# A change to a kernel

A Trainium2 kernel in Tile. Each change is traced through the code before it is run; then its result is given, and at the end why.

## The inputs

From the reference program:

~~~python
D_MODEL = 2048
BATCH = 1
SEQ = 512
DEPTH = 1
D_MIX = D_MODEL
D_CONV = D_MIX // 2
CONV_WIDTH = 3
N_HEADS = 8
HEAD_DIM = 128
D_ATTN = N_HEADS * HEAD_DIM
N_KV_HEADS = 2
GQA_GROUP = N_HEADS // N_KV_HEADS
D_KV = N_KV_HEADS * HEAD_DIM
N_BRANCH = 3
CMP_LEN = 32
CMP_STRIDE = 16
CMP_HIDDEN = 256
SLC_LEN = 64
N_SLC = 16
WINDOW = 512
Q_BLOCK = 128
ROPE_THETA = 10000.0
D_FF = 4 * D_MODEL
EPS = 1e-6
FORCE_BONUS = 1e4
D_IN = 3 * D_CONV + D_ATTN + 2 * N_BRANCH * D_KV + N_BRANCH * N_HEADS
kernel_name = "hybrid_shortconv_nsa_adaln_block"
_drawn_inputs = setup_inputs
def setup_inputs(seed: int = 0) -> dict:
    key = jax.random.key(seed)
    ks = jax.random.split(key, 24)
    f32 = jnp.float32
    def nrm(k, shape, s):
        return jax.random.normal(k, shape, f32) * s
    L = DEPTH
    return {
        "x": nrm(ks[0], (BATCH, SEQ, D_MODEL), 1.0),
        "c": nrm(ks[1], (BATCH, D_MODEL), 1.0),
        "w_ada": nrm(ks[2], (L, D_MODEL, 6 * D_MODEL), 0.5 * D_MODEL ** -0.5),
        "b_ada": nrm(ks[3], (L, 6 * D_MODEL), 0.02),
        "norm1_g": 1.0 + nrm(ks[4], (L, D_MODEL), 0.02),
        "w_in": nrm(ks[5], (L, D_MODEL, D_IN), D_MODEL ** -0.5),
        "conv_w": nrm(ks[6], (L, CONV_WIDTH, D_CONV), CONV_WIDTH ** -0.5),
        "conv_b": nrm(ks[7], (L, D_CONV), 0.02),
        "cmp_pe_k": nrm(ks[8], (L, CMP_LEN, HEAD_DIM), 0.1),
        "cmp_pe_v": nrm(ks[9], (L, CMP_LEN, HEAD_DIM), 0.1),
        "cmp_w1_k": nrm(ks[10], (L, CMP_LEN * HEAD_DIM, CMP_HIDDEN), (CMP_LEN * HEAD_DIM) ** -0.5),
        "cmp_w2_k": nrm(ks[11], (L, CMP_HIDDEN, HEAD_DIM), CMP_HIDDEN ** -0.5),
        "cmp_w1_v": nrm(ks[12], (L, CMP_LEN * HEAD_DIM, CMP_HIDDEN), (CMP_LEN * HEAD_DIM) ** -0.5),
        "cmp_w2_v": nrm(ks[13], (L, CMP_HIDDEN, HEAD_DIM), CMP_HIDDEN ** -0.5),
        "gnorm_conv_g": 1.0 + nrm(ks[14], (L, D_CONV), 0.02),
        "gnorm_attn_g": 1.0 + nrm(ks[15], (L, D_ATTN), 0.02),
        "w_out": nrm(ks[16], (L, D_MIX, D_MODEL), D_MIX ** -0.5),
        "norm2_g": 1.0 + nrm(ks[17], (L, D_MODEL), 0.02),
        "w_ff1": nrm(ks[18], (L, D_MODEL, D_FF), D_MODEL ** -0.5),
        "w_ff2": nrm(ks[19], (L, D_FF, D_MODEL), D_FF ** -0.5),
        "normf_g": 1.0 + nrm(ks[20], (D_MODEL,), 0.02),
    }
def setup_inputs(seed=0):
    import zlib
    import numpy as np
    out = dict(_drawn_inputs(seed))
    spreads = {}
    factors = {'norm1_g': 7.133,
     'conv_b': 191.53,
     'cmp_pe_k': 8.0,
     'cmp_pe_v': 13.234,
     'gnorm_conv_g': 112.316,
     'gnorm_attn_g': 109.901,
     'norm2_g': 18.091,
     'normf_g': 24.011}
    for name, (base, spread) in spreads.items():
        noise = np.random.default_rng([zlib.crc32(name.encode()), seed]).standard_normal(out[name].shape)
        drawn = base * np.exp(spread * noise) if base else spread * noise
        out[name] = __import__('jax').numpy.asarray(drawn.astype(out[name].dtype))
    for name, factor in factors.items():
        out[name] = (out[name] * factor).astype(out[name].dtype)
    return out
~~~

## The kernel

This version passes the check below. Parts that the changes do not touch are left out, as marked.

~~~python
import math
from itertools import cycle
from contextlib import ExitStack
import concourse.bass as bass
import concourse.tile as tile
from concourse import mybir
from concourse._compat import with_exitstack
F32 = mybir.dt.float32
F32R = mybir.dt.float32r
BF16 = mybir.dt.bfloat16
AF = mybir.ActivationFunctionType
OP = mybir.AluOpType
AX = mybir.AxisListType
P = 128
T = 512
D = 2048
NK = D // P
HD = 128
NG = 2
NR = 4
NQ = T // P
NCMP = (T - 32) // 16 + 1
EPS = 1e-6
NEG = -1e30
BIG = 3e38
SCALE = HD ** -0.5
BLOB = 1088
SLOT = 1024
WIDE = 1088
SHIFT = 16
VEC_W = 336 + 88
CST_W = 1281 - 1152 + 80
NMAIN = 29
NSIDE = 7
NWA = 8
NBANK = 6
NCV = 7
NU = 6
SLACK = 1.0
SOON = 10.0
STAND = 10.0
LATER = 1.3
BURST = 1.0
SPARE = 2.0
TABLE = 1.28
ROOM = 1.0
EARLIER = 30.0
NGATE = 10
KEEP = 0.0
V_BADA, V_N1, V_CW, V_CB, V_GC, V_GA, V_N2, V_NF, V_C, V_ID, V_END = \
    0, 96, 112, 136, 144, 152, 160, 176, 192, 208, 336
C_COS, C_SIN, C_MASK, C_CMASK, C_ROW, C_END = 0, 512, 1024, 1152, 1280, 1281
M_SH1, M_SC1, M_G1, M_SH2, M_SC2, M_G2 = range(6)
class Order:
    RATE, RUSH = 340e3, 365e3
# ... lines 56 to 58 left out
    def __init__(self, tc, tag, count, passes=1, pace=0.000456, rush=0.0, rate=RATE):
        self.tc, self.tag, self.count, self.passes = tc, tag, count, passes
        self.lane, self.kept, self.slack, self.wide, self.pace = 0, set(), 0.0, (0.11, 0.00182), pace
        self.rush, self.rate = rush, rate
        self.nodes, self.past, self.seen, self.rings = [], {}, {}, {}
        self.outer, self.loose, self.due, self.extra = set(), False, 0.0, 0.0
        for e in ("tensor", "vector", "scalar", "sync", "gpsimd"):
            setattr(self, e, Order.Engine(self, e, getattr(tc.nc, e)))
    class Engine:
        def __init__(self, order, name, real):
            self.order, self.name, self.real = order, name, real
        def __getattr__(self, op):
            def record(*args, **kw):
                self.order.record(self.name, op, getattr(self.real, op), args, kw)
            return record
# ... lines 74 to 87 left out
        for _, n in dims:
# ... lines 89 to 96 left out
    def meet(x, y):
        return any(a <= d and c <= b for a, b in x for c, d in y)
    @staticmethod
    def within(x, y):
        return all(any(c <= a and b <= d for c, d in y) for a, b in x)
    @staticmethod
    def width(ap):
        n = 1
        for _, c in list(ap.ap)[1:]:
            n *= c
        return n
# ... lines 108 to 135 left out
    def record(self, eng, op, real, args, kw):
# ... lines 137 to 150 left out
        for ap in outs + ins:
# ... lines 152 to 154 left out
            if name not in self.seen:
                self.seen[name] = []
                self.past[name] = []
                if ap.space != bass.MemoryType.DRAM and ap.tensor.tag == self.tag and name in read:
                    self.outer.add(name)
                elif ap.space != bass.MemoryType.DRAM and name not in read and name not in self.outer:
                    tag, bufs = ap.tensor.tag, ap.tensor.tag_meta.bufs
                    if tag == self.tag:
# ... lines 163 to 173 left out
        for ap in outs:
            name, at = Order.extent(ap)
            x.preds.update(i for i, w, to in self.past[name] if Order.meet(at, to))
            self.past[name] = [h for h in self.past[name] if not Order.within(h[2], at)]
            self.past[name].append((x.i, True, at))
        for ap in ins:
            name, at = Order.extent(ap)
# ... lines 181 to 186 left out
    def keep(self, tile):
        self.kept.add(tile.name)
    def emit(self):
# ... lines 190 to 213 left out
        for _, i in sorted(best[1]):
            ins = self.tc.keep_in_program_order(nodes[i].call())
            if nodes[i].born:
                if prev is not None:
                    self.tc.add_manual_dep(
# ... lines 219 to 222 left out
    def plan(self, ideal, t, fixed):
        nodes = self.nodes
        ends = {}
        for name, by in self.seen.items():
# ... lines 227 to 243 left out
        slots = sorted([0.0] * (self.count - len(self.outer)))
# ... lines 245 to 252 left out
        while len(out) < len(nodes):
            best = None
            for e in free:
# ... lines 256 to 259 left out
                for x, k, q in c:
                    at = max(free[e], x.ready + x.slack, wire - 2.0 if x.size else 0.0)
                    if x.born:
                        last = max(rank[n] for n in x.born)
                        if last >= len(given):
                            continue
                        at = max(at, given[last])
                    key = (at, k, x.late, x.i)
                    if best is None or key < best[0]:
# ... lines 269 to 296 left out
def hybrid_layer(ctx: ExitStack, tc: tile.TileContext, a, out):
    nc = tc.nc
    PSUM = bass.MemoryType.PSUM
    consts = ctx.enter_context(tc.tile_pool(name="consts", bufs=1))
    small = ctx.enter_context(tc.tile_pool(name="small", bufs=4))
    mainp = ctx.enter_context(tc.tile_pool(name="mainp", bufs=NMAIN))
    dram = ctx.enter_context(tc.tile_pool(name="dram", bufs=1, space=bass.MemoryType.DRAM))
    front = ExitStack()
    attc = front.enter_context(tc.tile_pool(name="attc", bufs=1))
    stage = front.enter_context(tc.tile_pool(name="stage", bufs=2))
    def slot(dtype=F32, name="m"):
        return mainp.tile([P, SLOT], dtype, name=name, tag="m")
    def pair(dtype=F32, name="m"):
        return slot(dtype, name)[:, :2 * T].rearrange("p (a b) -> p a b", a=2)
    proj = ExitStack()
    psp = proj.enter_context(tc.tile_pool(name="psp", bufs=8, space=PSUM))
    banks = cycle([psp.tile([P, T], F32, name="ps") for _ in range(8)])
    def bank():
        return next(banks)
    vec = consts.tile([P, VEC_W], F32, name="vec")[:, :V_END]
    eps = consts.tile([P, 1], F32, name="eps")
    ones = consts.tile([P, P], F32, name="ones")
    junk = small.tile([P, 1], F32, name="junk", bufs=1)
    fill = bank()
    def filler(engine, by=None):
        by = ones[:, None, :].to_broadcast([P, NQ, P]) if by is None else by
        cols = fill if len(by.shape) == 3 else fill[:, :by.shape[-1]]
        return engine.matmul(cols, ones, by, start=True, stop=True)
    tc.keep_in_program_order(nc.vector.memset(ones, 1.0))
    tc.keep_in_program_order(nc.vector.memset(eps, EPS))
    tc.keep_in_program_order(nc.scalar.activation(junk, eps, AF.Tanh))
    for _ in range(2):
# ... lines 329 to 332 left out
    ts = [small.tile([P, T], F32, name="t", tag="t", bufs=5) for _ in range(5)]
    scr, temps = ts[0].bitcast(BF16), cycle(ts[1:])
    accums = cycle([small.tile([P, T], F32, name="sacc", tag="acc2k", bufs=2) for _ in range(2)])
    kslc = [attc.tile([P, 2, 32 + T], F32R, name=f"kslc{g}") for g in range(NG)]
    vcmp = attc.tile([P, NG, 2, P], F32R, name="vcmp")
    causal = attc.tile([P, T], F32, name="causal")
    whl = [stage.tile([P, 2 * WIDE], F32R, name="wh") for _ in range(2)]
    whl = cycle([[t[:, :BLOB], t[:, WIDE:WIDE + BLOB]] for t in whl])
    wraw = cycle([stage.tile([P, WIDE], F32, name="raw", bufs=3)[:, :BLOB] for _ in range(3)])
    accs = cycle([small.tile([P, 2], F32, name="acc") for _ in range(4)])
    def temp(shape=(P, T), dtype=F32, name=None):
        t = next(temps)[:, :math.prod(shape[1:])].bitcast(dtype)
        if len(shape) == 4:
            return t.rearrange("p (a b c) -> p a b c", b=shape[2], c=shape[3])
        return t if len(shape) == 2 else t.rearrange("p (a b) -> p a b", b=shape[2])
    def accum(name=None):
        return next(accums)
    class lane:
        def __init__(self, n):
            self.n = n
        def __enter__(self):
            self.n, order.lane = order.lane, self.n
        def __exit__(self, *_):
            order.lane = self.n
    class wanted:
        def __enter__(self):
            order.due = SOON
        def __exit__(self, *_):
            order.due = 0.0
    class floating:
        def __enter__(self):
            order.loose = True
        def __exit__(self, *_):
            order.loose = False
# ... lines 367 to 379 left out
    def split(dst, src):
        nc.scalar.activation(dst[:, 0], src, AF.Copy)
        nc.vector.tensor_tensor(out=dst[:, 1], in0=src, in1=dst[:, 0].bitcast(F32), op=OP.subtract)
    def mm3(ps, lh, ll, rh, rl, start, stop, more=False):
        nc.tensor.matmul(ps, lh, rh, start=start, stop=False, skip_group_check=more)
        nc.tensor.matmul(ps, lh, rl, start=False, stop=False, skip_group_check=more)
        nc.tensor.matmul(ps, ll, rh, start=False, stop=stop, skip_group_check=more)
# ... lines 387 to 392 left out
    cst = attc.tile([P, CST_W], F32, name="cst")[:, :C_END - C_CMASK]
# ... lines 394 to 397 left out
    mod = consts.tile([P, 96], F32, name="mod")
    aff = consts.tile([P, 2 * NK], F32, name="aff")
    cs = [pair(name="cs") for _ in range(2)]
    csd = [dram.tile([P, 2, T], F32, name=f"csd{i}") for i in range(2)]
    half = small.tile([P, 72], F32, name="half", bufs=1)[:, :NK]
    nc.scalar.activation(half, vec[:, V_C:V_ID], AF.Tanh, scale=0.5)
    nc.vector.tensor_scalar(half, half, 1.0, 0.5, op0=OP.add, op1=OP.mult)
    sc = small.tile([P, NK], F32, name="sc", bufs=1)
    nc.vector.tensor_tensor(out=sc, in0=half, in1=vec[:, V_C:V_ID], op=OP.mult)
    nc.scalar.activation(junk, half[:, 0:1], AF.Sqrt)
    first_b = small.tile([P, NK], F32, name="bg", bufs=1)
# ... lines 409 to 412 left out
    def dot(w, i, acc):
        nc.vector.scalar_tensor_tensor(out=scr, in0=w, scalar=1.0, in1=cs[i].rearrange("p a b -> p (a b)"),
                                       op0=OP.mult, op1=OP.mult, accum_out=acc[i])
    late = attc.tile([P, 4, 2, NK], F32, name="late")
    LATE = {M_G1: 0, M_SC2: 1, M_SH2: 2}
    counted = dict.fromkeys(LATE, 0)
    def halves_of(n):
        which, k = divmod(n, NK)
        if which == M_G2:
            return [mod[:, m:m + 1] for m in (n, M_SC1 * NK + k)]
        if which not in LATE:
            acc = next(accs)
            return [acc[:, i:i + 1] for i in range(2)]
        return [late[:, LATE[which], i, k:k + 1] for i in range(2)]
# ... lines 427 to 461 left out
    def col(which, k):
        return mod[:, which * NK + k:which * NK + k + 1]
    def row_norm(bank, square, width, dst, t0=0, t1=NQ, slack=0.0, spread=0.0, table=None):
        total = bank()
        order.slack = slack
        for t in range(t0, t1):
            nc.tensor.matmul(total[:, t:t + 1], square[:, t * P:(t + 1) * P], ones[:, 0:1],
                             start=True, stop=True)
            order.slack = 0.0
        return row_bcast(bank, total[:, t0:t1], width, dst[:, t0 * P:t1 * P], spread, table)
    def row_bcast(bank, total, width, dst, spread=0.0, table=None):
        n = total.shape[-1]
        rs = small.tile([P, NQ], F32, name="rs")[:, :n]
# ... lines 475 to 483 left out
        for t in range(n):
            nc.tensor.matmul(ps[:, t * P:(t + 1) * P], rs[:, t:t + 1].to_broadcast([P, P]), ident,
                             start=True, stop=True)
            order.slack = 0.0
        if dst is not None:
            nc.scalar.activation(dst, ps[:, :n * P], AF.Copy)
        return ps
    def modulate(x, k, which, sh):
        t = temp(name="tmod")[:, :x.shape[-1]]
        nc.scalar.activation(t, x, AF.Identity, scale=aff[:, which * NK + k:which * NK + k + 1],
                                 bias=col(sh, k))
        return t
    def scale_col(which, k, sc, g, n=1):
        nc.vector.scalar_tensor_tensor(out=aff[:, which * NK + k:which * NK + k + n],
                                       in0=mod[:, sc * NK + k:sc * NK + k + n], scalar=1.0,
                                       in1=vec[:, g + k:g + k + n], op0=OP.add, op1=OP.mult)
    side = proj.enter_context(tc.tile_pool(name="side", bufs=NSIDE, reuse_waits="tile"))
    spreads = [bank() for _ in range(4)]
    lead = bank()
    def across(dst, cols, slack=0.0):
        order.slack = slack
        for t in range(cols.shape[-1]):
            nc.tensor.matmul(dst[:, t * P:(t + 1) * P], cols[:, t:t + 1].to_broadcast([P, P]), ident,
                             start=t == 0, stop=True, skip_group_check=True)
            order.slack = 0.0
    for i in range(2):
# ... lines 510 to 516 left out
    across(spreads[2], sc[:, 2 * NQ:3 * NQ])
    nc.tensor.matmul(lead[:, P:P + 1], row, ones[:, 0:1], start=True, stop=True)
    nc.scalar.activation(aff[:, 0:1], lead[:, P:P + 1], AF.Identity, scale=vec[:, V_N1:V_N1 + 1],
                         bias=first_b[:, 0:1])
# ... lines 521 to 531 left out
    sides = [side.tile([P, 2, T], F32R, name="h") for _ in range(NSIDE)]
# ... lines 533 to 548 left out
    def squares(i):
        if 2 * i >= NU:
            nc.sync.dma_start(out=xs[i], in_=a["xt"][i])
        sq = pair(name="sq2")
        nc.scalar.activation(sq, xs[i], AF.Square)
        order.nodes[-1].preds.add(us[min(i + 4, len(us) - 1)])
        if norm[0] is None:
            norm[0] = sq
        else:
            nc.vector.tensor_tensor(out=norm[0], in0=norm[0], in1=sq, op=OP.add)
    def root(st):
        sq = norm[0]
        nc.vector.tensor_tensor(out=sq[:, 0], in0=sq[:, 0], in1=sq[:, 1], op=OP.add)
        with floating():
            order.slack = ROOM
            for t in range(NQ):
                nc.tensor.matmul(st[:, t:t + 1], sq[:, 0, t * P:(t + 1) * P], ones[:, 0:1], start=t == 0, stop=True,
                                 skip_group_check=True)
                order.slack = 0.0
            rs = small.tile([P, NQ], F32, name="rs")
# ... lines 569 to 572 left out
    def tokens(k):
        x = xs[k // 2][:, k % 2]
        order.slack = STAND if k > NU + 1 else 0.0
        nc.vector.tensor_tensor(out=x, in0=x, in1=rb, op=OP.mult)
        order.slack = 0.0
        h = sides[k % NSIDE] if NU <= k < NU + NSIDE else pair(F32R, name="h_m")
        t = modulate(x, k, 0, M_SH1)
        nc.scalar.activation(h[:, 0], t, AF.Copy)
        return k, h, t
    def low(k, h, t):
        nc.vector.tensor_tensor(out=h[:, 1], in0=t, in1=h[:, 0].bitcast(F32), op=OP.subtract)
        hs[k] = h
    wb = small.tile([P, 16], F32, name="wb", bufs=1)
# ... lines 586 to 605 left out
    def biased(grp):
        for n in range((8, NCV)[grp]):
            nc.scalar.activation(part[grp, n], part[grp, n], AF.Identity, bias=wb[:, 8 * grp + n:8 * grp + n + 1])
    def rope(dst, ps):
        t = pair(name="rt")
        nc.vector.tensor_tensor(out=t[:, 0], in0=ps, in1=cos, op=OP.mult)
        yield 0.65
        nc.vector.tensor_tensor(out=t[0:64, 1], in0=ps[64:128], in1=sin[64:128], op=OP.mult)
        yield 0.65
        nc.vector.tensor_tensor(out=t[64:128, 1], in0=ps[0:64], in1=sin[0:64], op=OP.mult)
        yield 0.65
        nc.vector.tensor_tensor(out=dst, in0=t[:, 0], in1=t[:, 1], op=OP.add)
        yield 0.65
    def rope_split(dst, ps, scale):
        t = temp(name="rs2")
        yield from rope(t, ps)
        nc.scalar.activation(dst[:, 0], t, AF.Copy, scale=scale)
        yield 0.0
        nc.vector.scalar_tensor_tensor(out=dst[:, 1], in0=t, scalar=scale, in1=dst[:, 0].bitcast(F32),
                                           op0=OP.mult, op1=OP.subtract)
        yield 0.65
    kc, kwin = [], []
    def keys():
        kk = pair(name="kc")
        kc.extend(kk[:, g] for g in range(NG))
        for g in range(NG):
            yield from rope(kc[g], part[0, g])
        for g in range(NG):
            kwin.append(pair(F32R, name="kwin"))
            pairs = [rope_split(kslc[g][:, :, 32:], part[0, 4 + g], 1.0),
                     rope_split(kwin[g], part[0, 6 + g], 1.0)]
            for a_, b_ in zip(*pairs):
                yield a_ + b_
# ... lines 639 to 660 left out
    BY_PART = (0, 1, 2, 3)
# ... lines 662 to 666 left out
    def blob(s):
        name, k = steps[s]
        return weights(a[name][k], cols=NCV * P if name == "w_cv" else 1024, fast=s == 0)
    raw_tokens(0)
    w = blob(0)
    for _ in ada_steps(M_SC1 * NK + 1):
# ... lines 673 to 676 left out
    for s, (name, k) in enumerate(steps[:-1]):
        grp = 0 if name == "w_kv" else 1
        width = (8, NCV)[grp]
        first, last = (grp, k) in begins and k == 0, (grp, k) in finals
        if (grp, k) in begins:
            ps = [bank() for _ in range(width)]
            for n in range(width) if k else ():
                if k == NU:
                    nc.vector.tensor_tensor(out=ps[n], in0=part[grp, n], in1=rb, op=OP.mult)
                elif n % 2:
                    nc.vector.tensor_copy(ps[n], part[grp, n])
                else:
# ... lines 689 to 692 left out
        if s in BY_PART:
            for j, (w_, h_) in enumerate(((wh, 0), (wl, 0), (wh, 1))):
                for n in range(width):
                    nc.tensor.matmul(ps[n], w_[:, n * P:(n + 1) * P], h[:, h_], start=first and j == 0,
                                     stop=False, skip_group_check=True)
        for n in range(width) if s not in BY_PART else ():
            c = slice(n * P, (n + 1) * P)
            mm3(ps[n], wh[:, c], wl[:, c], h[:, 0], h[:, 1], first, k == NK - 1, True)
        ready += 0.7 * width
        if s < NU - 1:
# ... lines 703 to 717 left out
        if s > 4 and plain:
            squares(plain.pop(0))
        if last:
            for n in range(width):
                if (grp, n) not in part:
# ... lines 723 to 748 left out
    def other():
        return next(others)
    def more_ada(n):
        for _ in range(min(n, len(todo))):
            m = todo.pop(0)
            acc = halves_of(m)
            for i in range(2):
                w = ring[turn[0] % 4]
                turn[0] += 1
                order.slack = SLACK
                nc.sync.dma_start(out=w, in_=a["w_ada"][2 * m + i])
                order.slack = 0.0
                dot(w, i, acc)
            bias_in(m, acc)
# ... lines 763 to 765 left out
    def tick():
        if background:
            try:
                with lane(-1):
                    next(background[0])
            except StopIteration:
                background.pop(0)
    def project(src, tiles):
        ps = bank()
        for half in range(2):
            wh, wl = ahead.pop() if ahead else weights(src(half))
            for j in range(8):
                k = half * 8 + j
                s = slice(j * P, (j + 1) * P)
                mm3(ps, wh[:, s], wl[:, s], tiles[k][:, 0], tiles[k][:, 1], k == 0, k == NK - 1)
            tick()
            more_ada(1)
        return ps
# ... lines 784 to 802 left out
        def load(blk):
            both = []
            for which in range(2):
                w = slot(name="sw")[:, :1024]
                nc.sync.dma_start(out=w, in_=a["cmp_w1"][which * 8 + blk])
                both.append((w, len(order.nodes) - 1))
            return both
# ... lines 810 to 893 left out
    gates = attc.tile([P, NQ, NG, NR, 3], F32, name="gates")
# ... lines 895 to 922 left out
    def head(n):
        q = pair(F32R, name="q")
        with wanted():
            for _ in rope_split(q, raws[n], SCALE):
                pass
        qs.append(q)
    def mixed(j):
        y = ys[j // 2][:, j % 2]
        nc.vector.scalar_tensor_tensor(out=y, in0=y, scalar=vec[:, V_GC + j:V_GC + j + 1], in1=rc,
                                       op0=OP.mult, op1=OP.mult)
        m = pair(F32R, name="mix")
        with wanted():
            split(m, y)
        mix.append(m)
    def between():
        for n in range(NR):
            head(n)
            yield
        for j in range(8):
            mixed(j)
            if j % 2:
                yield
# ... lines 945 to 947 left out
        for at, k in enumerate(order_k):
# ... lines 949 to 973 left out
    pa = att.enter_context(tc.tile_pool(name="pa", bufs=8, reuse_waits="tile"))
    psw = att.enter_context(tc.tile_pool(name="psw", bufs=2, space=PSUM, reuse_waits="tile"))
    pss = att.enter_context(tc.tile_pool(name="pss", bufs=3, space=PSUM, reuse_waits="tile"))
    pst = att.enter_context(tc.tile_pool(name="pst", bufs=2, space=PSUM, reuse_waits="tile"))
    psv = att.enter_context(tc.tile_pool(name="psv", bufs=1, space=PSUM, reuse_waits="tile"))
    ssq = attc.tile([P, NG, NQ], F32, name="ssq")
# ... lines 980 to 983 left out
    pws = cycle([psw.tile([P, T], F32, name="pw") for _ in range(2)])
    scores = cycle([pss.tile([P, T], F32, name="s") for _ in range(3)])
    turned = cycle([pst.tile([P, T], F32, name="pt") for _ in range(2)])
    pvs = cycle([psv.tile([P, T], F32, name="pv")])
    ps_ = cycle([pa.tile([P, T], F32, name="p") for _ in range(8)])
    tts = cycle([pa.tile([P, 2, T], F32R, name="tt", bufs=3) for _ in range(3)])
    pcs = cycle([attc.tile([P, NR + 3, 32], F32, name="pc", bufs=2) for _ in range(2)])
    cols4 = {n: cycle([small.tile([P, NR], F32, name=n) for _ in range(4)]) for n in ("nm", "sm", "cf", "rs")}
# ... lines 992 to 1004 left out
    def attention(g, qb):
        L = (qb + 1) * P
# ... lines 1007 to 1012 left out
        for b in (1, 2):
# ... lines 1014 to 1018 left out
            for r in range(NR):
                q = qs[g * NR + r]
                s = next(scores)
                with lane(1):
                    nc.tensor.matmul(s[:, :w], q[:, 0, qc], kt[:, 0, c0:c0 + w], start=True, stop=False)
                    nc.tensor.matmul(s[:, :w], q[:, 0, qc], kt[:, 1, c0:c0 + w], start=False, stop=False)
                    nc.tensor.matmul(s[:, :w], q[:, 1, qc], kt[:, 0, c0:c0 + w], start=False, stop=True)
                p = next(ps_)
                nc.vector.tensor_tensor_reduce(out=p[:, :L], in0=s[:, o:w], in1=causal[:, T - L:], scale=-1.0,
# ... lines 1028 to 1035 left out
            nc.vector.reciprocal(cf, sm)
            nc.vector.tensor_tensor(out=cf, in0=cf, in1=gates[:, qb, g, :, b], op=OP.mult)
            for r in range(NR):
                p = probs[b, r]
                nc.vector.tensor_scalar(p[:, :L], p[:, :L], cf[:, r:r + 1], None, op0=OP.mult)
        if L == T:
            s = next(scores)
            with lane(1):
                for r in range(NR):
                    q = qs[g * NR + r]
                    mm3(s[:, r * 32:r * 32 + 32], q[:, 0, qc], q[:, 1, qc], kslc[g][:, 0, :32],
                        kslc[g][:, 1, :32], True, True)
            nc.vector.tensor_tensor(out=pc, in0=s[:, :P].rearrange("p (r n) -> p r n", r=NR),
                                    in1=cm[:, None, :].to_broadcast([P, NR, 32]), op=OP.add)
        nm, sm, cf = (next(cols4[n]) for n in ("nm", "sm", "cf"))
        nc.vector.tensor_reduce(out=nm, in_=pc, axis=AX.X, op=OP.max, negate=True)
        nc.vector.tensor_tensor(out=pc, in0=pc, in1=nm[:, :, None].to_broadcast([P, NR, 32]), op=OP.add)
        nc.scalar.activation(pc, pc, AF.Exp)
        if g and L == T:
            exps.append(order.nodes[-1].i)
            order.extra = TABLE
            nc.scalar.activation(junk, eps, AF.Sqrt)
            order.nodes[-1].preds.update(exps)
            order.extra = 0.0
        nc.vector.tensor_reduce(out=sm, in_=pc, axis=AX.X, op=OP.add)
        nc.vector.reciprocal(cf, sm)
        if qb == 0:
            nc.vector.scalar_tensor_tensor(out=cf, in0=cf, scalar=rowv, in1=gates[:, qb, g, :, 0],
                                           op0=OP.mult, op1=OP.mult)
        else:
            nc.vector.tensor_tensor(out=cf, in0=cf, in1=gates[:, qb, g, :, 0], op=OP.mult)
        nc.vector.tensor_tensor(out=pc, in0=pc, in1=cf[:, :, None].to_broadcast([P, NR, 32]), op=OP.mult)
        pv = next(pvs)
        for b in (1, 2):
            for kb in range(qb + 1):
                pt = next(turned)
                for r in range(NR):
                    nc.tensor.transpose(pt[:, r * P:(r + 1) * P], probs[b, r][:, kb * P:(kb + 1) * P], ident)
                tt = next(tts)
                split(tt, pt)
                v = vv[g, kb][:, :, (b - 1) * P:b * P]
                mm3(pv, v[:, 0], v[:, 1], tt[:, 0], tt[:, 1], b == 1 and kb == 0, b == 2 and kb == qb)
            if b == 1:
                pt = next(turned)
                pcf = pcx.rearrange("p r n -> p (r n)")
                for r in range(NR):
                    nc.tensor.transpose(pt[:, r * P:(r + 1) * P], pcf[:, r * 32:r * 32 + P], ident)
                tt = next(tts)
                split(tt, pt)
                mm3(pv, vcmp[:, g, 0], vcmp[:, g, 1], tt[:, 0], tt[:, 1], False, False)
        sq = temp(name="sq")
        nc.scalar.activation(sq, pv, AF.Square)
        for r in range(NR):
            j = g * NR + r
            nc.scalar.activation(ya[j][:, qc], pv[:, r * P:(r + 1) * P], AF.Copy, scale=vec[:, V_GA + j:V_GA + j + 1])
        sr = temp([P, P], name="sr")
        nc.vector.tensor_reduce(out=sr, in_=sq.rearrange("p (r t) -> p t r", r=NR), axis=AX.X, op=OP.add)
        st = next(turned)
        nc.tensor.matmul(st[:, 0:1], sr, ones[:, 0:1], start=True, stop=True)
        nc.vector.tensor_copy(ssq[:, g, qb:qb + 1], st[:, 0:1])
    for m in range(2):
        out_conv(m)
    tot = small.tile([P, NQ], F32, name="tot")
    ra = accum("rc")
    def attention_norm(q0, q1):
        c = slice(q0 * P, q1 * P)
        nc.vector.tensor_tensor(out=tot[:, q0:q1], in0=ssq[:, 0, q0:q1], in1=ssq[:, 1, q0:q1], op=OP.add)
        with floating():
            row_bcast(lambda: next(turned), tot[:, q0:q1], 1024, ra[:, c], table=AF.Exp if q0 == 0 else None)
        for y in yp:
            nc.vector.tensor_tensor(out=y[:, :, c], in0=y[:, :, c],
                                    in1=ra[:, None, c].to_broadcast([P, 2, c.stop - c.start]), op=OP.mult)
    ya, yp = [], []
    m = 2
    for g in range(NG):
        for r in range(NR):
            if r % 2 == 0:
                y2 = pair(name="ya")
                yp.append(y2)
            ya.append(y2[:, r % 2])
        for qb in range(NQ):
            attention(g, qb)
            if g and qb == 1:
                attention_norm(0, 2)
            if g == 0:
                head(NR + qb)
            for _ in range(1 + (g and qb < 3)):
                out_conv(m)
                m += 1
    mixa = []
    with wanted():
        attention_norm(2, 4)
        for j in range(8):
            mt = pair(F32R, name="mixa")
            order.keep(mt)
            split(mt, ya[j])
            mixa.append(mt)
    while m < NK:
        out_conv(m)
        m += 1
    oa = [weights(a["w_oa"][k]) for k in range(2)]
    order.emit()
    att.close()
    front.close()
    nc = order = Order(tc, x1[0].tensor.tag, NMAIN, pace=0.000444)
    order.wide = (0.235, 0.00205)
    ffn = ExitStack()
    ffp = ffn.enter_context(tc.tile_pool(name="ffp", bufs=2, reuse_waits="tile"))
    psf = ffn.enter_context(tc.tile_pool(name="psf", bufs=8, space=PSUM, reuse_waits="tile"))
    HT = T // 2
    rw = cycle([ffp.tile([P, 1024], F32, name="rw", tag=f"rw{i}", bufs=1) for i in range(6)])
    hl = cycle([ffp.tile([P, 2048 + 4 * SHIFT], F32R, name="hl", tag=f"hl{i}", bufs=1) for i in range(3)][::-1])
    class Low:
        def __init__(self, t, at, moved):
            self.t, self.at, self.moved = t, at, moved
        def __getitem__(self, cols):
            a, b = cols[1].start, cols[1].stop
            o = self.at + (SHIFT if self.moved and a >= 7 * P else 0)
            return self.t[:, o + a:o + b]
        def parts(self):
            return [slice(0, 7 * P), slice(7 * P, 8 * P)] if self.moved else [slice(0, 8 * P)]
    place = [0]
    ffp.tile([P, SHIFT], F32, name="shift", bufs=1)
    sg = {t: cycle([ffp.tile([P, 1024], d, name="sg", bufs=2) for _ in range(2)])
          for t, d in (("first", F32R), ("sums", F32), ("last", F32R))}
    gt = cycle([ffp.tile([P, 2, 2, HT], F32R, name="gt", bufs=3) for _ in range(3)])
    gb = cycle([ffp.tile([P, 2, HT], F32R, name="gb", bufs=1)])
    p1s = cycle([ffp.tile([P, HT], F32, name="p1", bufs=3) for _ in range(3)])
    banks = [psf.tile([P, T], F32, name="pf") for _ in range(8)]
    banks = cycle(banks[2:] + banks[:2])
    LO, HI = slice(0, HT), slice(HT, T)
    halves = (LO, HI)
    whole = slice(0, T)
    def bankf():
        return next(banks)
    def raw_blob(src):
        raw = next(rw)
        nc.sync.dma_start(out=raw, in_=src)
        return raw
    def hl_tile(moved=False):
        t, o = next(hl), place[0] * SHIFT
        return t[:, o:o + 1024], Low(t, 1024 + o, moved)
    def hilo(dst, src, minus=False):
        high, low = dst
        nc.scalar.activation(high, src, AF.Copy, scale=-1.0 if minus else 1.0)
        for c in low.parts() if isinstance(low, Low) else [slice(0, 1024)]:
            x, h = src[:, c], high[:, c].bitcast(F32)
            if minus:
                nc.vector.scalar_tensor_tensor(out=low[:, c], in0=x, scalar=-1.0, in1=h,
                                               op0=OP.mult, op1=OP.subtract)
            else:
                nc.vector.tensor_tensor(out=low[:, c], in0=x, in1=h, op=OP.subtract)
        return dst
    def square_into(sacc, xm, c, first):
        if first:
            nc.scalar.activation(sacc[:, c], xm, AF.Square)
        else:
            sq = temp(name="sq")[:, c]
            nc.scalar.activation(sq, xm, AF.Square)
            nc.vector.tensor_tensor(out=sacc[:, c], in0=sacc[:, c], in1=sq, op=OP.add)
    def residual(ps, m, c):
        xm = x1[m // 2][:, m % 2, c]
        nc.vector.scalar_tensor_tensor(out=xm, in0=ps, scalar=col(M_G1, m), in1=xm,
                                       op0=OP.mult, op1=OP.add)
        square_into(sacc, xm, c, m == 0)
    x1d = [dram.tile([P, 2, T], F32, name=f"x1d{i}") for i in range(NK // 2)]
    sacc = accum()
    def gates_left():
        again = [slot(name="cs")[:, :1024] for _ in range(2)]
        for i in range(2):
            nc.sync.dma_start(out=again[i], in_=csd[i].rearrange("p a b -> p (a b)"))
        wide = [slot(name="wa")[:, :1024] for _ in range(4)]
        for k in range(NK - NGATE, NK):
            n = M_G2 * NK + k
            for i in range(2):
                w = wide[2 * (k % 2) + i]
                order.slack = SLACK
                nc.sync.dma_start(out=w, in_=a["w_ada"][2 * n + i])
                order.slack = 0.0
                nc.vector.scalar_tensor_tensor(out=w, in0=w, scalar=1.0, in1=again[i], op0=OP.mult, op1=OP.mult,
                                               accum_out=halves_of(n)[i])
        c = slice(M_G2 * NK, M_G2 * NK + NK)
        v = mod[:, M_SC1 * NK:M_SC1 * NK + NK]
        nc.vector.tensor_tensor(out=mod[:, c], in0=mod[:, c], in1=v, op=OP.add)
        nc.vector.tensor_tensor(out=mod[:, c], in0=mod[:, c], in1=vec[:, V_BADA + c.start:V_BADA + c.stop], op=OP.add)
    gates_left()
    pm = [bankf() for _ in range(8)]
    for k in range(8):
        wh, wl = oa[k] if k < 2 else hilo(hl_tile(), raw_blob(a["w_oa"][k]))
        for i in range(8):
            s = slice(i * P, (i + 1) * P)
            mm3(pm[i], wh[:, s], wl[:, s], mixa[k][:, 0], mixa[k][:, 1], k == 0, k == 7)
    for i in range(8):
        residual(pm[i][:, whole], i, whole)
        if i % 2:
            nc.gpsimd.dma_start(out=x1d[i // 2], in_=x1[i // 2])
    place[0] = 1
    kept = []
    for i in range(8):
        if i < 3:
            dst = hl_tile()
        elif i == 3:
            dst = [next(sg["first"]) for _ in range(2)]
        elif i == 4:
            dst = [next(gt).rearrange("p a b c -> p (a b c)")
                   for _ in range(2)]
        else:
            dst = [slot(F32R, name="kw")[:, :1024] for _ in range(2)]
        kept.append(hilo(dst, raw_blob(a["w_oa2"][i])))
    def late_out(hf):
        ps = [bankf() for _ in range(4)]
        for i in range(8):
            wh, wl = kept[i]
            for k in range(8):
                s = slice(k * P, (k + 1) * P)
                mm3(ps[i % 4][:, halves[i // 4]], wh[:, s], wl[:, s], mixa[k][:, 0, halves[hf]],
                    mixa[k][:, 1, halves[hf]], k == 0, k == 7)
        for i in range(8):
            c = halves[hf]
            residual(ps[i % 4][:, halves[i // 4]], 8 + i, c)
            if i % 2:
                j = 4 + i // 2
                nc.gpsimd.dma_start(out=x1d[j][:, :, c], in_=x1[j][:, :, c])
    B1, U6, T5, B2, T7, B3, T4 = range(7)
    r2 = accum("rc")
    tok = [[None] * 4 for _ in range(7)]
    def tslot():
        return slot(F32R, name="tk")[:, :4 * HT].rearrange("p (k h t) -> p k h t", k=2, h=2)
    def tsplit(dst, src):
        nc.scalar.activation(dst[:, :, 0], src, AF.Copy)
        nc.vector.tensor_tensor(out=dst[:, :, 1], in0=src, in1=dst[:, :, 0].bitcast(F32), op=OP.subtract)
    def sub(dst, x, y, op=OP.subtract):
        nc.vector.tensor_tensor(out=dst, in0=x, in1=y, op=op)
    def normed(kp, hf):
        c = halves[hf]
        x = x1[kp]
        t = temp((P, 2, HT), name="xr")
        nc.vector.tensor_tensor(out=t, in0=x[:, :, c], in1=r2[:, None, c].to_broadcast([P, 2, HT]),
                                op=OP.mult)
        for u in range(2):
            k = 2 * kp + u
            nc.scalar.activation(x[:, u, c], t[:, u], AF.Identity, scale=aff[:, NK + k:NK + k + 1],
                                 bias=col(M_SH2, k))
    def half_norm(hf, dst):
        with floating():
            row_norm(bankf, sacc, D, dst, 2 * hf, 2 * hf + 2, ROOM, ROOM)
    def low_tokens():
        for kp in range(8):
            normed(kp, 0)
            for u, i in ((0, B1), (1, B2)):
                if kp % 2 == 0:
                    tok[i][kp // 2] = tslot()
                split(tok[i][kp // 2][:, kp % 2], x1[kp][:, u, LO])
    def high_tokens():
        for q in range(4):
            tok[T5][q], tok[B3][q] = tslot(), tslot()
            t5 = temp((P, 2, HT), name="t5")
            for j in range(2):
                x = x1[2 * q + j]
                normed(2 * q + j, 1)
                sub(t5[:, j], x[:, 0, HI], x[:, 0, LO])
                split(tok[B3][q][:, j], x[:, 1, HI])
            tsplit(tok[T5][q], t5)
        for q in range(4):
            t7, u6, t4 = [temp((P, 2, HT), name="t") for _ in range(3)]
            for j in range(2):
                x = x1[2 * q + j]
                sub(t7[:, j], x[:, 0, HI], x[:, 1, HI])
                sub(u6[:, j], x[:, 0, LO], t7[:, j])
                sub(t4[:, j], x[:, 1, LO], u6[:, j])
            for i, t in ((T7, t7), (U6, u6), (T4, t4)):
                tok[i][q] = tslot()
                tsplit(tok[i][q], t)
    def operands(raw, n, minus=False):
        def tile(i):
            return hl_tile(n < 6 or n % 7 == i)
        a11, a21, a22, a12 = raw
        s1, s2 = [next(sg["sums"]) for _ in range(2)]
        sub(s1, a21, a22, OP.add)
        sub(s2, s1, a11, OP.add)
        yield hilo(tile(0), a11)
        yield hilo(tile(1), s2)
        yield hilo(tile(2), s1, minus)
        yield hilo(tile(3), a12)
        sub(a21, a21, a11, OP.add)
        yield hilo(tile(4), a21)
        sub(s2, s2, a12, OP.add)
        yield hilo(tile(5), s2)
        yield hilo(tile(6), a22)
    def run(ps, w, toks, first, last, base=0, n=8, c=LO):
        wh, wl = w
        for k in range(n):
            s = slice((base + k) * P, (base + k + 1) * P)
            t = toks[k // 2][:, k % 2]
            mm3(ps[:, c], wh[:, s], wl[:, s], t[:, 0], t[:, 1], first and k == 0, last and k == n - 1, True)
    CHAIN = {B1: ("a", True, False), U6: ("b", True, False), T5: ("c", True, False),
             B2: ("a", False, True), T7: ("b", False, False), B3: ("c", False, True),
             T4: ("b", False, True)}
    gd = [[[dram.tile([P, 2, 2, HT], F32R, name=f"g{f}_{i}_{j}") for j in range(2)] for i in range(7)]
          for f in range(8)]
    g12d = [dram.tile([P, 2, 2, HT], F32R, name=f"g7_{j}") for j in range(2)]
    def outcome(p, x, y, zv):
        z, v = zv
        sub(z[:, 0], x[:, 0], y[:, 1])
        sub(z[:, 1], y[:, 1], y[:, 0])
        sub(v[:, 0], z[:, 0], y[:, 0], OP.add)
        sub(v[:, 1], x[:, 1], v[:, 0])
        for src, idx in ((x, (B1, B2)), (z, (T5, T7)), (v, (U6, T4))):
            g = next(gt)
            tsplit(g, src)
            for j in range(2):
                nc.gpsimd.dma_start(out=gd[p // 4][idx[j]][p % 4 // 2][:, p % 2], in_=g[:, j])
        for j, dst in enumerate((gd[p // 4][B3], g12d) if p >= 28 else (gd[p // 4][B3],)):
            g = temp((P, 2, HT), F32R, name="g12") if j else next(gb)
            split(g, y[:, j])
            nc.gpsimd.dma_start(out=dst[p % 4 // 2][:, p % 2], in_=g)
    def ff1(p):
        raw = [raw_blob(a["w_f1"][p, b]) for b in range(4)]
        ps = {}
        x, y = temp((P, 2, HT), name="gx"), temp((P, 2, HT), name="gy")
        for i, w in enumerate(operands(raw, p, True)):
            ch, first, last = CHAIN[i]
            if first:
                ps[ch] = bankf()
            run(ps[ch], w, tok[i], first, True)
            b = ps[ch][:, :HT]
            if i == B1:
                p1 = next(p1s)
                nc.scalar.activation(p1, b, AF.Copy)
            elif i == U6:
                sub(y[:, 1], p1, b)
            elif i == T5:
                sub(y[:, 0], b, p1, OP.add)
            elif i == B2:
                nc.scalar.activation(x[:, 0], b, AF.Relu)
            elif i == T7:
                sub(y[:, 0], b, y[:, 0])
            elif i == B3:
                sub(y[:, 1], b, y[:, 1], OP.add)
                nc.scalar.activation(y, y, AF.Relu)
                nc.scalar.activation(y, y, AF.Square)
            elif i == T4:
                sub(x[:, 1], b, p1)
                nc.scalar.activation(x[:, 1], x[:, 1], AF.Relu)
        nc.scalar.activation(x, x, AF.Square)
        outcome(p, x, y, [temp((P, 2, HT), name="gz") for _ in range(2)])
    A11, A21, A22, A12 = range(4)
    NP = 3
    plan = [(p, b, i, u, 0, i == B1) for p in range(NP)
            for b, i, u in ((A11, B1, 0), (A21, B1, 1), (A12, B2, 0), (A22, B2, 1))]
    for p, blobs in ((2, (A21, A12, A22, A11)), (0, (A21, A22, A11, A12)), (1, (A11, A21, A12, A22))):
        for n, b in enumerate(blobs):
            u = int(b in (A21, A22))
            plan.append((p, b, T5 if b in (A11, A21) else B3, u, 1,
                         all((c in (A21, A22)) != u for c in blobs[:n])))
    makes = {0: (5,), 2: (6,), 4: (7,), 5: (8,), 6: (9,), 7: (10,), 8: (11,), 12: (15,), 13: (18,), 14: (19,),
             15: (20,), 18: (21,), 19: (22,), 20: (23,)}
    stay = {12: 9, 13: 10, 14: 11, 16: 1, 17: 3}
    made, results, firsts = {}, {}, {}
    spare = slot(name="snap")[:, :1024]
    def make(n):
        p, b = plan[n][:2]
        if n == 1:
            dst = [next(sg["first"]) for _ in range(2)]
        elif n == 3:
            dst = [next(gt).rearrange("p a b c -> p (a b c)")
                   for _ in range(2)]
        else:
            dst = hl_tile(True)
        made[n] = hilo(dst, raw_blob(a["w_f1"][p, b]))
    def results_of(p):
        x, y, z, v = [temp((P, 2, HT)) for _ in range(4)]
        for u in range(2):
            nc.scalar.activation(x[:, u], results[p, u][:, LO], AF.Relu)
            sub(y[:, 1 - u], firsts[p, u], results[p, u][:, HI], OP.add)
        nc.scalar.activation(x, x, AF.Square)
        nc.scalar.activation(y, y, AF.Relu)
        nc.scalar.activation(y, y, AF.Square)
        outcome(p, x, y, (z, v))
    def part(n):
        p, b, i, u, hf, first = plan[n]
        if hf == 0 and first:
            results[p, u] = bankf()
        run(results[p, u], made[stay.get(n, n)], tok[i], first, True, c=halves[hf])
        if i == B1:
            firsts[p, u] = spare[:, (2 * p + u) * HT:(2 * p + u + 1) * HT] if p < 2 \
                else next(p1s)
            nc.scalar.activation(firsts[p, u], results[p, u][:, LO], AF.Copy)
        for m in makes.get(n, ()):
            make(m)
    late_out(0)
    half_norm(0, r2)
    low_tokens()
    late_out(1)
    for n in range(5):
        make(n)
    for n in range(12):
        part(n)
    half_norm(1, r2)
    high_tokens()
    for n in range(12, 24):
        part(n)
        if n in (17, 19, 23):
            results_of({17: 2, 19: 0, 23: 1}[n])
    for p in range(NP, 32):
        ff1(p)
    ngate = consts.tile([P, NK], F32, name="ngate")
# ... lines 1443 to 1447 left out
    def update(m, c, src, neg=False):
        xm = x1[m // 2][:, m % 2, c]
        gate = ngate[:, m:m + 1] if neg else col(M_G2, m)
        nc.vector.scalar_tensor_tensor(out=xm, in0=src, scalar=gate, in1=xm, op0=OP.mult, op1=OP.add)
    def final(m, c, alone=None):
        xm = x1[m // 2][:, m % 2, c]
        if alone is not None:
            nc.scalar.activation(alone, xm, AF.Square)
        else:
            square_into(sacc, xm, c, m == (c == HI))
        nc.scalar.activation(xm, xm, AF.Copy, scale=vec[:, V_NF + m:V_NF + m + 1])
    def finish_high():
        c = halves[1]
        with floating():
            row_norm(bankf, sacc, D, rf, 2, 4, LATER, 0.4)
        scale_high(0, 6)
    def scale_high(k0, k1, after=None):
        c = halves[1]
        o = out[1].rearrange("(k p u t) -> k p u t", p=P, u=2, t=HT)
        for k in range(k0, k1):
            xk = x1[k][:, :, c]
            nc.vector.tensor_tensor(out=xk, in0=xk, in1=rf[:, None, c].to_broadcast([P, 2, HT]), op=OP.mult)
            if after is not None:
                order.nodes[-1].preds.add(after)
            nc.sync.dma_start(out=o[k], in_=xk)
    def finish_low(parts):
        total = bankf()
        def add(n):
            for t in range(2):
                nc.tensor.matmul(total[:, t:t + 1], parts[n][:, t * P:(t + 1) * P], ones[:, 0:1], start=n == t == 0,
                                 stop=n == len(parts) - 1, skip_group_check=True)
        for n in range(len(parts) - 1):
            add(n)
        with floating():
            add(len(parts) - 1)
        rs = small.tile([P, NQ], F32, name="rs")[:, :2]
# ... lines 1484 to 1501 left out
    def shared(mp):
        update(2 * mp, HI, base[mp])
        update(2 * mp + 1, HI, base[mp], True)
        update(2 * mp + 1, LO, base[mp], True)
    def residual_pairs():
        nonlocal temps
        for k in range(len(x1), len(x1) + 2):
            x1.append(pair(name="x1"))
            nc.sync.dma_start(out=x1[k], in_=x1d[k])
        if len(base) < len(x1):
            for e in ([next(temps) for _ in range(2)] if base else [spare]):
                base.extend(e[:, j * HT:(j + 1) * HT] for j in range(e.shape[1] // HT))
            if len(base) > 4:
                temps = cycle([next(temps) for _ in range(3)])
    def plain(q):
# ... lines 1517 to 1521 left out
        for b in (0, 3, 1, 2):
            dst = hl_tile() if b != 2 else [next(sg["last"]) for _ in range(2)]
            w[b] = hilo(dst, raw_blob(a["w_f2"][28 + q, b]))
        lone = temp(name="lone")
# ... lines 1526 to 1544 left out
    for f in range(8):
        for i in range(7):
# ... lines 1547 to 1549 left out
            if f == 0 and i == T5:
                residual_pairs()
        last = f == 7
        for q in range(3 if last else 4):
            raw = [raw_blob(a["w_f2"][4 * f + q, b]) for b in range(4)]
            ps = [{}, {}]
            for i, w in enumerate(operands(raw, 4 * f + q)):
# ... lines 1557 to 1559 left out
                for j in range(2):
                    mp = 2 * q + j
                    m = 2 * mp
                    if first:
                        ps[j][ch] = bankf()
                    run(ps[j][ch], w, tok[i], first, True, 4 * j, 4)
                    b = ps[j][ch][:, :HT]
                    if i == B1:
                        if f == 0:
                            nc.scalar.activation(base[mp], b, AF.Copy)
                        else:
                            sub(base[mp], b, base[mp], OP.add)
                        if last:
                            shared(mp)
                    elif i == U6:
                        update(m, HI, b, True)
                    elif i == T5:
                        update(m + 1, HI, b, True)
                    elif i == B2:
                        update(m, LO, b)
                        if last:
                            final(m, LO)
                    elif i == T7:
                        update(m + 1, HI, b)
                        if last:
                            final(m + 1, HI)
                    elif i == B3:
                        update(m, HI, b)
                        if last:
                            final(m, HI)
                    else:
                        update(m + 1, LO, b)
                        if last:
                            final(m + 1, LO)
    plain(3)
# ... lines 1595 to 1616 left out
    def tiles(w):
        k, n = w.shape
        h = k // 1024
        return w.reshape(h, 8, P, n // P, P).transpose(3, 0, 2, 1, 4).reshape(h * n // P, P, 1024)
    def cols(v):
        return v.reshape(-1, P).T
    def quads(w):
        w = w.reshape(-1, 2, 2, P, 1024)
        return np.stack([w[:, 0, 0], w[:, 1, 0], w[:, 1, 1], w[:, 0, 1]], axis=1)
# ... lines 1626 to 1654 left out
OUT_SHAPE = (2, D * T // 2)
def unpack(out):
    import numpy as np
    low = out[0].reshape(2, 2, P, 2, T).transpose(1, 2, 0, 3, 4).reshape(T // 2, D)
    high = out[1].reshape(NK // 2, P, 2, T // 2).transpose(3, 0, 2, 1).reshape(T // 2, D)
    return np.concatenate([low, high]).reshape(1, T, D)
def kernel(**inputs):
# ... lines 1662 to 1667 left out
    args = {k[3:]: nc.dram_tensor(k, v.shape, mybir.dt.from_np(v.dtype), kind="ExternalInput").ap()
            for k, v in arrays.items()}
    out = nc.dram_tensor("out", OUT_SHAPE, F32, kind="ExternalOutput").ap()
# ... lines 1671 to 1675 left out
~~~

## The check

Each version is built for the chip and then run in the instruction-level simulator with its race detector on. The run must end, and the outputs must be finite and agree with the reference within bounds. A version can fail by a data race, a semaphore race, a deadlock, NaN or inf, wrong values, a read of memory that it has not written, or a refusal by the build. The simulator fills memory that was never written with NaN and refuses most reads of bytes that still belong to an earlier tile. Tile gives a tile its slot at its first write; tiles of one tag take their slots in the order in which the code first writes them, while other ready work may be reordered; a deadlock over slots is found when the kernel is built.

## Change 1, to the kernel above

~~~diff
--- before.py
+++ after.py
@@ -1233,12 +1233,16 @@
     kept = []
     for i in range(8):
         if i < 3:
-            dst = hl_tile()
+            dst = hl_tile(True)
         elif i == 3:
             dst = [next(sg["first"]) for _ in range(2)]
         elif i == 4:
             dst = [next(gt).rearrange("p a b c -> p (a b c)")
                    for _ in range(2)]
+        elif i == 5:
+            dst = [next(sg["sums"]).bitcast(F32R) for _ in range(2)]
+        elif i == 6:
+            dst = [next(sg["last"]) for _ in range(2)]
         else:
             dst = [slot(F32R, name="kw")[:, :1024] for _ in range(2)]
         kept.append(hilo(dst, raw_blob(a["w_oa2"][i])))
~~~

### Trace

1. Hunk, in order.
 - `i < 3`: `hl_tile()` becomes `hl_tile(True)`. Same three `hl` tiles; the last 128 low columns move by `SHIFT`.
 - `i == 5`: the pair moves from two `m` slots of `mainp` to both `sg["sums"]` tiles, seen as F32R.
 - `i == 6`: the pair moves from two `m` slots to both `sg["last"]` tiles, F32R already.
 - `i == 7` alone keeps `slot(F32R, name="kw")`, so four `m` slots fewer are taken. No semaphore or PSUM line changes.

2. Bounds of `hl_tile(True)`. `place[0] = 1` gives o = 16. High is columns 16 to 1040. Low starts at 1040; `parts()` gives 0:896 and 896:1024. The first lands at 1040 to 1936, the second, with 16 more, at 1952 to 2080. The tile is `2048 + 4 * SHIFT` = 2112 wide. Is the reader consistent? `late_out` reads `wl[:, s]` with s = k*128 to (k+1)*128. For k = 0, a = 0, giving 1040. For k = 3, a = 384, giving 1424. For k = 7, a = 896 meets `a >= 7 * P`, giving 1952. No slice straddles 896 and the gap 1936:1952 is never read. Closed by `__getitem__`.

3. Operands of the new pairs. `hilo` writes high with `nc.scalar.activation(high, src, AF.Copy...)` and low with a subtract on the vector engine; both are [128, 1024] in SBUF. `high[:, c].bitcast(F32)` on an F32R view of an F32 tile has equal element size. `low` is no `Low`, so one slice 0:1024 is used. The matmuls of `late_out` then read F32R on both sides.

4. Slots of the `sg` tiles. The creation is `ffp.tile([P, 1024], d, name="sg", bufs=2) for _ in range(2)` for the three keys "first", "sums", "last": six tiles, no `tag=`. Do they have six slots or two? The neighbours `rw` and `hl` pass `tag=f"rw{i}"` with `bufs=1` to be separate; the `sg` tiles carry one name and `bufs=2`, hence one tag with two slots. The split of "first" and "last", both F32R, into different tile objects also fits a time-shared pair of slots. So first, sums and last take over from each other: F0, F1, then S0, S1, then L0, L1.

5. Lifetimes before the change. F0/F1 are written at `kept[3]`, read in both `late_out` calls, and, the cycle having length two, handed out again by `make(1)`: `dst = [next(sg["first"]) for _ in range(2)]`. The last readers follow from `stay = {..., 16: 1, ...}`: `part(16)` reads `made[1]`. S0/S1 are first written in `operands` by `sub(s1, a21, a22, OP.add)` and `sub(s2, s1, a11, OP.add)`, at `ff1(3)`, after part 23. L0/L1 are first written in `plain`, after the `operands` uses. Each group ends before the next begins.

6. Lifetimes after the change. i = 3: F0, F1 get the two slots. i = 5: S0, S1 need their first write, which needs F0 and F1 released. A release waits for all accessors of the tile, so it waits for `make(1)`'s writes and for the matmuls of `part(1)` and `part(16)`.
 Can those run before S0 is written? `part(1)` needs `tok[B1]`, written by `low_tokens()`, which reads `r2` from `half_norm(0, r2)`, which reads `sacc` after the `residual` calls of `late_out(0)`. `late_out(0)` at i = 5 reads `kept[5]`, that is S0 and S1. The chain is:
 write S0 -> release F0 -> part(16) -> part(1)'s tokens -> late_out(0) -> read of S0 -> write S0.
 It is a closed cycle.

7. Could the `Order` class dissolve it by reordering? Its `preds` keep write before read, so `late_out(0)` stays behind the S0 write and the tokens stay behind `late_out(0)`. The body of `emit` and `plan` is partly left out, but no ordering of instructions removes true data dependences. `reuse_waits="tile"` on `ffp` changes how a reuse waits, not the number of slots, as far as the printed code shows.

8. i = 6 by the same reasoning. L0 and L1 need S0 and S1 released, and those are still accessed by `operands` in every later `ff1(p)` and in the down projection, all behind `late_out(0)`, which reads L0 at i = 6. A second closed cycle.

9. Remaining places. `gt` has three tiles with `bufs=3`; `kept[4]` takes two and `make(3)` the next two in rotation; no tile object shares another's slot, so this is unaffected. The `m` slots only lose demand. `make(n)` for hl tiles takes the cycle in the same order as before, since only the layout inside a tile changed.

10. Weighing. The moved low columns are sound. The certain fault on every schedule is the slot cycle: six `sg` tiles over two slots, with "sums" first written while "first" still has uses that depend on reading "sums"; "last" repeats it. The remaining uncertainty is whether the unnamed tag really follows `name="sg"`. The forecast is a deadlock over slots, found when the kernel is built.

Verdict before the run: it deadlocks (chance of passing: 6 in 100).

### Result

The version deadlocked.

~~~text
DeadlockException: Deadlock detected!
Tile sg_5497 (needed by I-6007, InstActivation from kernel.py::142) is waiting for a slot of tag 'sg' (without tag= or offset=, a tile's tag is its name) of pool 'ffp' (bufs=2); all of that tag's slots are held by sg_5495, sg_5496.
If the tiles on a line above must be live at the same time, raise bufs= for their tag or give some of them another tag.
  line 1675, in kernel: with tile.TileContext(nc) as tc:
~~~

## Why change 1 failed

Another version passed the same check. Against the failing version:

~~~diff
--- before.py
+++ after.py
@@ -1239,10 +1239,6 @@
         elif i == 4:
             dst = [next(gt).rearrange("p a b c -> p (a b c)")
                    for _ in range(2)]
-        elif i == 5:
-            dst = [next(sg["sums"]).bitcast(F32R) for _ in range(2)]
-        elif i == 6:
-            dst = [next(sg["last"]) for _ in range(2)]
         else:
             dst = [slot(F32R, name="kw")[:, :1024] for _ in range(2)]
         kept.append(hilo(dst, raw_blob(a["w_oa2"][i])))
~~~

The six `sg` tiles come from `ffp.tile([P, 1024], d, name="sg", bufs=2)` without `tag=`. The message states the rule: a tile's tag is then its name. So the "first", "sums" and "last" tiles share two slots.

`kept[3]` writes both "first" tiles. With the added `elif i == 5`, the pair from `next(sg["sums"])` must be first written at `kept[5]`. The message's I-6007, an InstActivation needing sg_5497, is likely `nc.scalar.activation(high, src, ...)` of that `hilo`. sg_5495 and sg_5496 hold the slots, likely the two "first" tiles.

A "first" tile is released only after its last access. `make(1)` writes the same tiles again, and `part(1)` and `part(16)` read them, the latter through `stay`. `part(1)` needs tokens from `low_tokens()`, which needs `r2` from `half_norm(0, r2)`, which needs `sacc`, completed by `residual` in `late_out(0)`. `late_out(0)` itself reads `kept[5]`, so the chain closes on itself.

The repair deletes the `elif i == 5` and `elif i == 6` branches, and both pairs come again from `slot(F32R, name="kw")`. This is a cure: "sums" is then first written in `operands` from `ff1(3)` on, and "last" in `plain`, each after the previous group's uses. The passing version keeps `hl_tile(True)`, so that edit was not the cause.

On a chip. The build stops while the instructions are being ordered, so no program exists and nothing reaches a chip.

The trace in hindsight. The forecast was right, and by the true cause. Steps 4 and 6 decided it: six tiles of one name over two slots, and the cycle from the first "sums" write through the "first" tiles' release, `part(16)` and `late_out(0)` back to `kept[5]`. Step 4 inferred the shared tag from the missing `tag=`, and step 10 left that as a doubt; the message settles it with tag 'sg' and bufs=2. Step 7 partly rested on the left-out bodies of `emit` and `plan`. The second cycle in step 8, through "last", was not run alone; the passing version lacks it, since its branch is removed too. The soundness of `hl_tile(True)` in step 2 is borne out by the passing version, which still has that line.

To carry over. When a change borrows a tile for an earlier use, find every tile with the same tag or, without `tag=`, the same name, and compare the count with `bufs`. Then check that the last access to the tile it displaces, including later rewrites of that tile object, does not depend on the borrowed tile's data.
